# A change to a kernel

A Trainium2 kernel in Tile for eight cores. Each change is traced through the code before it is run; then its result is given, and at the end why.

## The inputs

From the reference program:

~~~python
D_MODEL = 1024
BATCH = 1
SEQ = 256
DEPTH = 1
MEM_LEN = 256
D_RNN = D_MODEL
LRU_HEADS = 16
LRU_HEAD_DIM = D_RNN // LRU_HEADS
LRU_CONV = 4
LRU_C = 8.0
D_CONV = D_MODEL
CONF_KERNEL = 31
N_BRANCH = 2
D_IN = 2 * D_RNN + 2 * D_CONV + N_BRANCH * D_MODEL
XA_HEADS = 4
XA_HEAD_DIM = D_MODEL // XA_HEADS
N_EXPERTS = 32
TOP_K = 4
D_EXPERT = D_MODEL
SWIGLU_ALPHA = 1.702
SWIGLU_LIMIT = 7.0
MOE_BLOCK = 256
NORM_EPS = 1e-5
kernel_name = "hybrid_rglru_conformer_xattn_moe_encoder"
~~~

The reference program's inputs, by name, type and shape, before any split over the cores:

~~~text
x: bfloat16 [1, 256, 1024]
mem: bfloat16 [1, 256, 1024]
norm_mix_g: bfloat16 [1, 1024]
w_in: bfloat16 [1, 1024, 6144]
b_branch_gate: bfloat16 [1, 2, 1024]
lru_conv_w: bfloat16 [1, 4, 1024]
lru_conv_b: bfloat16 [1, 1024]
lru_w_a: bfloat16 [1, 2, 16, 64, 64]
lru_b_a: bfloat16 [1, 2, 1024]
lru_w_i: bfloat16 [1, 2, 16, 64, 64]
lru_b_i: bfloat16 [1, 2, 1024]
lru_lambda: bfloat16 [1, 2, 1024]
w_rnn_out: bfloat16 [1, 1024, 1024]
conf_dw_w: bfloat16 [1, 31, 1024]
conf_dw_b: bfloat16 [1, 1024]
conf_ln_g: bfloat16 [1, 1024]
conf_ln_b: bfloat16 [1, 1024]
w_conf_out: bfloat16 [1, 1024, 1024]
w_out: bfloat16 [1, 1024, 1024]
norm_xa_g: bfloat16 [1, 1024]
norm_mem_g: bfloat16 [1, 1024]
xa_w_q: bfloat16 [1, 1024, 1024]
xa_w_kv: bfloat16 [1, 1024, 2048]
xa_w_o: bfloat16 [1, 1024, 1024]
norm_ffn_g: bfloat16 [1, 1024]
router_w: bfloat16 [1, 1024, 32]
router_b: bfloat16 [1, 32]
exp_w_up: bfloat16 [1, 32, 1024, 2048]
exp_b_up: bfloat16 [1, 32, 2048]
exp_w_down: bfloat16 [1, 32, 1024, 1024]
exp_b_down: bfloat16 [1, 32, 1024]
final_norm_g: bfloat16 [1024]
~~~

## The kernel

This version passes the check below. Parts that the changes do not touch are left out, as marked.

~~~python
import concourse.bass as bass
from concourse import mybir
BF = mybir.dt.bfloat16
F32 = mybir.dt.float32
I32 = mybir.dt.int32
AF = mybir.ActivationFunctionType
ALU = mybir.AluOpType
AX = mybir.AxisListType
ALL = ("core_a", "core_b", "hbm")
RG = [list(range(8))]
EPS = 1e-5
DEBUG = ""
NRING = 6
SLOT = 4096
NTMP = 10
CAP = 64
def input_shard_spec():
    col = (None, None, ALL)
    return {
        "b_branch_gate": col,
        "lru_conv_w": col,
        "lru_conv_b": (None, ALL),
        "lru_w_a": (None, None, ALL, None, None),
        "lru_b_a": col,
        "lru_w_i": (None, None, ALL, None, None),
        "lru_b_i": col,
        "lru_lambda": col,
        "w_rnn_out": col,
        "conf_dw_w": col,
        "conf_dw_b": (None, ALL),
        "conf_ln_g": (None, ALL),
        "conf_ln_b": (None, ALL),
        "w_conf_out": col,
        "w_out": col,
        "norm_xa_g": (None, ALL),
        "xa_w_q": (None, None, ("core_a", "core_b")),
        "xa_w_o": col,
        "norm_ffn_g": (None, ALL),
        "router_w": (None, ALL, None),
        "exp_w_up": (None, ALL, None, None),
        "exp_b_up": (None, ALL, None),
        "exp_w_down": (None, ALL, None, None),
        "exp_b_down": (None, ALL, None),
        "final_norm_g": (ALL,),
    }
def kernel(tc, ins, outs):
    nc = tc.nc
    V, S, G, T = nc.vector, nc.scalar, nc.gpsimd, nc.tensor
    out = outs[0]
    def dep(a, b):
        tc.add_manual_dep(
            a.ins, b.ins.name,
            mybir.DependencyInfo(mybir.DependencyClass.Sync, mybir.DependencyReason.DATA),
            reason="bounded load queue")
    with tc.sbuf_pool(name="cst", bufs=1) as cp, tc.sbuf_pool(name="tmp", bufs=NTMP) as tp, tc.sbuf_pool(name="big", bufs=1) as bp:
        names = [0]
        def sb(shape, dt=F32, pool=cp):
            names[0] += 1
            return pool.tile(shape, dt, name=f"t{names[0]}")
        def tmp(shape, dt=F32):
            return tp.tile(shape, dt, name="tmp")
        def at(off, shape, dt=BF):
            names[0] += 1
            return bp.tile(shape, dt, name=f"b{names[0]}", offset=int(off))
        BX = 0
        M1 = [24832 + i * SLOT for i in range(9)]
        M2 = [24832 + (9 + i) * SLOT for i in range(7)]
        M3 = [24832 + (16 + i) * SLOT for i in range(4)]
        RS = [24832 + (20 + i) * SLOT for i in range(NRING)]
        M4 = [24832 + (20 + NRING + i) * SLOT for i in range(3)]
        st_sb, stg = sb([128, 4]), sb([128, 8, 4])
        yr, yrg = sb([128, 512], BF), at(M3[0], [128, 8, 512])
        sl, slg = [sb([128, 256], BF) for _ in range(2)], [at(M3[2 + a], [128, 8, 256]) for a in range(2)]
        x2p, x2g = [sb([128, 97]) for _ in range(2)], [sb([128, 8, 97]) for _ in range(2)]
        rec = [sb([128, 8, 128], BF) for _ in range(2)]
        x3p, x3g = [sb([128, 65]) for _ in range(2)], [sb([128, 8, 65]) for _ in range(2)]
        mgo, oo = ([sb([128, 256], BF) for _ in range(2)] for _ in range(2))
        x1p = at(BX + 20512, [128, 4, 2, 129], F32)
        ident = sb([128, 128], BF)
        G.memset(ident[:], 0.0)
        G.affine_select(out=ident[:], in_=ident[:], compare_op=ALU.not_equal, fill=1.0, base=0,
                        pattern=[[-1, 128]], channel_multiplier=1)
        mhalf = sb([128, 4])
        V.memset(mhalf[:], -0.5)
        pid = nc.sync.partition_id()
        xt = at(M1[3], [128, 2, 1024])
        nc.sync.dma_start(out=xt[:], in_=ins["x"][0].rearrange("(a p) f -> p a f", p=128))
        R0, R1, R2 = sb([8, 128], BF), sb([50, 128], BF), sb([7, 128], BF)
        row = {}
        n = 0
        for nm, ap, cnt, eng in (
            ("gmix", ins["norm_mix_g"][0].rearrange("(k p) -> k p", p=128), 8, R0),
            ("dw", ins["conf_dw_w"][0], 31, R1),
            ("cw", ins["lru_conv_w"][0], 4, R1), ("cb", ins["lru_conv_b"][:, :], 1, R1),
            ("lam", ins["lru_lambda"][0], 2, R1), ("ba", ins["lru_b_a"][0], 2, R1), ("bi", ins["lru_b_i"][0], 2, R1),
            ("gmem", ins["norm_mem_g"][0].rearrange("(k p) -> k p", p=128), 8, R1),
            ("db", ins["conf_dw_b"][:, :], 1, 0), ("lg", ins["conf_ln_g"][:, :], 1, 0),
            ("lb", ins["conf_ln_b"][:, :], 1, 0), ("bg", ins["b_branch_gate"][0], 2, 0),
            ("gxa", ins["norm_xa_g"][:, :], 1, 0), ("gff", ins["norm_ffn_g"][:, :], 1, 0),
        ):
            n = {"dw": 8, "db": 60}.get(nm, n)
            row[nm] = (n, cnt, ap)
            if eng:
                n0 = n - (0 if eng is R0 else 8)
                (G if nm in ("lam", "ba", "bi", "gmem") else S).dma_start(out=eng[n0:n0 + cnt, :], in_=ap)
            if nm == "cb":
                S.activation(sb([128, 1])[:], mhalf[:, 0:1], AF.Tanh)
            n += cnt
        def small(*nms):
            for nm in nms:
                n, c, ap = row[nm]
                nc.sync.dma_start(out=R2[n - 60:n - 60 + c, :], in_=ap)
        wbd = at(M1[6] + 8960, [128, 4, 128])
        G.memset(wbd[:], 0.0)
        def gatew(gi, nm):
            for h in range(2):
                nc.sync.dma_start(
                    out=wbd[h * 64:(h + 1) * 64, gi:gi + 2, h * 64:(h + 1) * 64],
                    in_=ins[nm][0, :, h].rearrange("z i j -> i z j"))
        wi = at(M1[0], [128, 6, 8, 128])
        wv_in = ins["w_in"][0].rearrange("(k p) (s f) -> p s k f", p=128, s=6)
        def load_wi(s):
            nc.sync.dma_start(out=wi[:, s], in_=wv_in[:, s, :, bass.ds(pid * 128, 128)])
# ... lines 124 to 136 left out
        def colw(nm, off, rows="(p k) f -> p k f"):
            t = at(off, [128, 8, 128])
            nc.sync.dma_start(out=t[:], in_=ins[nm][0].rearrange(rows, p=128))
            return t
        rw, rbr, fgr, bup, bdn = sb([128, 32], BF), sb([1, 32], BF), sb([1, 128], BF), sb([64, 128], BF), sb([4, 1024], BF)
# ... lines 142 to 154 left out
        wo = colw("xa_w_o", M2[4] + 2048, "(k p) f -> p k f")
        order = RS + [M1[3], M1[1], M1[6], M1[7], M1[8], M1[0], M2[0], M1[2], M1[4], M1[5]] + M3 + [M2[3], M2[5], M2[6], M2[1], M2[2]] + M4 + [M2[4]]
        sched = [("u", 0), ("u", 1), ("d", 0), ("u", 2), ("d", 1), ("u", 3), ("d", 2), ("d", 3)]
        bank = {"u": [[] for _ in range(4)], "d": [[] for _ in range(4)]}
        srcs = []
        for kind, e in sched:
            for k in range(8 if kind == "u" else 4):
                if kind == "u":
                    src = ins["exp_w_up"][0, e, k * 128:(k + 1) * 128, :]
                    srcs.append((kind, e, [src[:, 0:1024], src[:, 1024:2048]]))
                else:
                    src = ins["exp_w_down"][0, e, k * 256:(k + 1) * 256, :]
                    srcs.append((kind, e, [src[0:128, :], src[128:256, :]]))
        done, freed = [0], [0]
        def halves_to(n_, ins_=None):
            while done[0] < min(n_, 2 * len(srcs)):
                i, h = divmod(done[0], 2)
                kind, e, src = srcs[i]
                if h == 0:
                    bank[kind][e].append(at(order[i % len(order)], [128, 2, 1024]))
                d = nc.sync.dma_start(out=bank[kind][e][-1][:, h], in_=src[h])
                if ins_ is not None:
                    dep(d, ins_)
                done[0] += 1
        def burst(n_, ins_=None):
            halves_to(min(done[0] + n_, 2 * len(order)), ins_)
        def used():
            freed[0] += 1
            halves_to(2 * (freed[0] + len(order)))
        burst(14)
        identf = sb([128, 128])
        V.tensor_copy(identf[:], ident[:])
        tri = sb([128, 128], BF)
        G.memset(tri[:], 1.0)
        G.affine_select(out=tri[:], in_=tri[:], compare_op=ALU.is_ge, fill=0.0, base=0,
                        pattern=[[1, 128]], channel_multiplier=-1)
        io_i = sb([128, CAP], I32)
        G.iota(io_i[:], pattern=[[1, CAP]], base=1, channel_multiplier=0)
        onesb = sb([128, 128], BF)
        V.memset(onesb[:], 1.0)
        onesf = sb([128, 128])
        V.memset(onesf[:], 1.0)
        iot = sb([128, CAP], BF)
        V.tensor_copy(iot[:], io_i[:])
        vpad = sb([128, 2, 286], BF)
        V.memset(vpad[:], 0.0)
        xpad = sb([128, 2, 259], BF)
        V.memset(xpad[:], 0.0)
        mg, og = ([at(M + a * SLOT, [128, 8, 256]) for a in range(2)] for M in (BX, BX + 8192))
        x1g = at(BX + 16384, [128, 8, 129], F32)
        cc_cm = tc.collective(replica_groups=RG, sems=15,
                              shared_outs=[t[:] for t in (stg, yrg, *slg, *mg, x1g, *og, *x2g, *rec, *x3g)])
        cc = cc_cm.__enter__()
        sem = list(cc.sems)
        H = [slice(a * 128, (a + 1) * 128) for a in range(2)]
        def split(dst, src):
            S.copy(dst[:, 0], src)
            return V.tensor_tensor(dst[:, 1], src, dst[:, 0], op=ALU.subtract)
        DEAL = "R (j k) f -> S (R j) k f"
        def gather(dst, src, pattern="R p f -> S p R f"):
            s = sem.pop()
            dst = dst[:]
            inc = cc.remote_dma_broadcast_einops(dst, src[:], remote_sem=s, repeat=pattern, sizes={"k": 8} if pattern is DEAL else None)
            cc.wait_inc(s, inc, acquire=[dst])
        def pow_m05(dst, src, n_):
            G.tensor_tensor(dst, src, mhalf[:, 0:n_], op=ALU.pow)
        def rstd_of(ss, n_=2):
            t = sb([128, n_])
            r = sb([128, n_])
            V.tensor_scalar(t[:], ss, 1.0 / 1024, EPS, op0=ALU.mult, op1=ALU.add)
            pow_m05(r[:], t[:], n_)
            return r
        fin_dbg = []
        psU_cm = tc.psum_pool(name="psU", bufs=1)
# ... lines 229 to 231 left out
        def ps(shape, dt=F32):
            return pp.tile(shape, dt, name="ps")
        def mm(o, l, r, i, n_):
            T.matmul(o, l, r, start=(i == 0), stop=(i == n_ - 1))
        wrm = sb([128, 512], BF)
        V.memset(wrm[:], 0.0)
        pw = ps([128, 512])
        vec = sb([128, 96])
        def rows(R, n, lo):
            p = ps([128, n], BF)
            T.transpose(p[:], R[:], ident[0:n, 0:n])
            V.tensor_copy(vec[:, lo:lo + n], p[:])
        def vc(nm, i=0, w=1):
            return vec[:, row[nm][0] + i:row[nm][0] + i + w]
        hvec = sb([128, 96])
        def hv(nm, i=0, w=1):
            return hvec[:, row[nm][0] + i:row[nm][0] + i + w]
# ... lines 249 to 252 left out
        def prep_vectors():
            V.tensor_scalar(hident[:], ident[:], 0.5, None, op0=ALU.mult)
            V.tensor_copy(vecb[:, 0:58], vec[:, 0:58])
            V.tensor_scalar(hvec[:, 0:58], vec[:, 0:58], 0.5, None, op0=ALU.mult)
            d0 = row["dw"][0] + 16
            G.tensor_tensor(dg[:, 16:31], hident[:].unsqueeze(1).to_broadcast([128, 15, 128]),
                            vecb[:, d0:d0 + 15].unsqueeze(2).to_broadcast([128, 15, 128]), op=ALU.mult)
        def taps(js):
            for j in js:
                V.tensor_scalar(dg[:, j], hident[:], vc("dw", j), None, op0=ALU.mult)
        def taps4():
            V.tensor_tensor(dg[:, 31:35], identf[:].unsqueeze(1).to_broadcast([128, 4, 128]),
                            vc("cw", 0, 4).unsqueeze(2).to_broadcast([128, 4, 128]), op=ALU.mult)
# ... lines 266 to 284 left out
        def prep_rows():
            pb = ps([128, 160])
            T.matmul(pb[:, 0:32], onesb[0:1, :], rbr[:], start=True, stop=True)
            T.matmul(pb[:, 32:160], onesb[0:1, :], fgr[:], start=True, stop=True)
            V.tensor_copy(bro[:], pb[:])
            V.tensor_copy(rwf[:], rw[:])
        def norm_stats(src):
            ss = sb([128, 2])
            junk, jv = tmp([128, 1024], BF), tmp([128, 1024], BF)
            V.tensor_tensor_reduce(out=jv[:], in0=src[:, 1], in1=src[:, 1], scale=1.0, scalar=0.0, op0=ALU.mult, op1=ALU.add, accum_out=ss[:, 1:2])
            S.activation(junk[:], src[:, 0], AF.Square, accum_out=ss[:, 0:1])
            return ss
        def norm_T(src, bs):
            pq = {b: ps([128, 2, 256], BF) for b in bs}
            for b in bs:
                for i in range(2):
                    for a in range(2):
                        k = 2 * b + i
                        T.transpose(pq[b][:, i, a * 128:(a + 1) * 128], src[:, a, k * 128:(k + 1) * 128], ident[:])
            return pq
        def norm_split(pq, gname, o):
            for b in pq:
                for i in range(2):
                    S.activation(o[:, 2 * b + i, 0], pq[b][:, i], AF.Copy, scale=vc(gname, 2 * b + i))
                for i in range(2):
                    kk = 2 * b + i
                    V.scalar_tensor_tensor(o[:, kk, 1], pq[b][:, i], vc(gname, kk), o[:, kk, 0], op0=ALU.mult, op1=ALU.subtract)
        def bcast_rows(cols):
            w = cols.shape[1]
            p = ps([128, w * 128])
            for j in range(w):
                T.matmul(p[:, j * 128:(j + 1) * 128], cols[:, j:j + 1].to_broadcast([128, 128]), identf[:], start=True, stop=True)
            return p
        ET = mybir.EngineType
# ... lines 319 to 323 left out
        def warm(n):
            p = pu2.tile([128, 512], F32, name="pu")
            for _ in range(n):
                T.matmul(p[:], wrm[:, 0:128], wrm[:], start=True, stop=True)
# ... lines 328 to 345 left out
        def zacc(p, s, lo=0, hi=16):
            for i in range(lo, hi):
                mm(p[:], wi[:, s, i // 2], hT[:, i // 2, i % 2], i, 16)
        def zout(p):
            o = tmp([128, 256])
            V.tensor_tensor(o[:], p[:], rbc[:], op=ALU.mult)
            return o
# ... lines 353 to 377 left out
        def conv(lo, hi):
            for j in range(lo, hi):
                mm(pc[:], dg[:, j // 2], vpad[:, j % 2, j // 2:j // 2 + 256], j, 62)
# ... lines 381 to 398 left out
        V.tensor_tensor_reduce(out=mjunk[:], in0=memt[:, 0], in1=memt[:, 0], scale=1.0, scalar=0.0, op0=ALU.mult, op1=ALU.add, accum_out=ssm[:, 0:1])
# ... lines 400 to 460 left out
        def keys(p, dt, lo, hi):
            for k in range(lo, hi):
                mm(p[:], wk[:, k // 2, dt * 128:(dt + 1) * 128], mT[:, k // 2, k % 2], k, 16)
        def values(mt):
            p = ps([128, 256])
            for k in range(16):
                mm(p[:], mT[:, k // 2, k % 2, mt * 128:(mt + 1) * 128], wv[:, k // 2], k, 16)
            return p
        def vout(mt, p):
            S.mul(Vm[:, mt], p[:], mr[:, mt:mt + 1])
# ... lines 471 to 492 left out
        def mm2(o, w, x, a=None):
            for k in range(16):
                c = (k % 2) * 256 if a is None else (k % 2) * 128
                mm(o[:], w[:, k // 2], x[:, k // 2, c:c + (256 if a is None else 128)], k, 16)
# ... lines 497 to 499 left out
        def merge(a):
            p = ps([128, 128])
            mm2(p, wcf, slg[a], a)
            V.scalar_tensor_tensor(tg1[:, H[a]], tg1[:, H[a]], 1.0, p[:], op0=ALU.add, op1=ALU.mult)
            V.tensor_tensor(tg0[:, H[a]], tg0[:, H[a]], tg1[:, H[a]], op=ALU.add)
            sent = split(mgo[a][:].rearrange("p (h t) -> p h t", h=2), tg0[:, H[a]])
            gather(mg[a], mgo[a], DEAL)
            return sent
# ... lines 508 to 528 left out
        inc = cc.remote_dma_broadcast_einops(x1g[:], x1p[:].rearrange("p j a c -> p (j a) c"), remote_sem=s_, rearrange="R p S c -> S p R c")
        cc.wait_inc(s_, inc, acquire=[x1g[:]])
        burst(12, sent)
        vout(0, values(0))
# ... lines 533 to 535 left out
        dri = sb([128, 128])
        V.tensor_reduce(t1[:], x1g[:, :, 128:129].rearrange("p r s -> p s r"), axis=AX.X, op=ALU.add)
        rs1 = rstd_of(t1[:], 1)
        V.tensor_scalar(sc1[:], rs1[:], 1.0 / 16, None, op0=ALU.mult)
        pq = [ps([128, 128]) for _ in range(2)]
        for dt in range(2):
            for k in range(16):
                mm(pq[dt][:], wq[:, k // 2, dt * 128:(dt + 1) * 128],
                   x1g[:, k // 2, (k % 2) * 64:(k % 2) * 64 + 64].bitcast(BF), k, 16)
            (S.copy if dt else V.tensor_copy)(q_t[:, dt], pq[dt][:])
        psc = ps([128, 256])
        for dt in range(2):
            mm(psc[:], q_t[:, dt], KT[:, dt], dt, 2)
        pv1 = values(1)
        V.tensor_reduce(mx[:], psc[:], axis=AX.X, op=ALU.max)
        V.scalar_tensor_tensor(nb[:], mx[:], -1.0, sc1[:], op0=ALU.mult, op1=ALU.mult)
        S.activation(Pf[:], psc[:], AF.Exp, scale=sc1[:], bias=nb[:], accum_out=sm[:])
        vout(1, pv1)
        V.reciprocal(ri[:], sm[:])
        V.tensor_scalar(dri[:], identf[:], ri[:], None, op0=ALU.mult)
        ppt = [ps([128, 128]) for _ in range(2)]
        for mt in range(2):
            T.matmul(ppt[mt][:], Pf[:, mt * 128:(mt + 1) * 128], dri[:], start=True, stop=True)
            (S.copy if mt else V.tensor_copy)(PT[:, mt], ppt[mt][:])
        for dt in range(2):
            po = ps([128, 128])
            for mt in range(2):
                mm(po[:], Vm[:, mt, dt * 128:(dt + 1) * 128], PT[:, mt], mt, 2)
            sent = split(oo[dt][:].rearrange("p (h t) -> p h t", h=2), po[:])
            gather(og[dt], oo[dt])
        burst(5, sent)
        warm(7)
        pw_ = [ps([128, 128]) for _ in range(2)]
        for dt in range(2):
            for a in range(2):
                for j in range(8):
                    mm(pw_[a][:], wo[:, j // 2 * 2 + dt], og[dt][:, j // 2 * 2 + a, (j % 2) * 128:(j % 2) * 128 + 128], dt * 8 + j, 16)
        x2T, xgf, xgb, sq2 = sb([128, 256]), tmp([128, 256]), sb([128, 256], BF), tmp([128, 256])
        for a in range(2):
# ... lines 575 to 578 left out
            pxl, ptx = ps([128, 33]), ps([128, 128], BF)
            T.matmul(pxl[:, 0:32], xgf[:, H[a]], rwf[:], start=True, stop=True)
            T.matmul(pxl[:, 32:33], sq2[:, H[a]], onesf[:, 0:1], start=True, stop=True)
            T.transpose(ptx[:], xgb[:, H[a]], ident[:])
            V.tensor_copy(x2p[a][:, 64:97], pxl[:])
            sent = V.tensor_copy(x2p[a][:, 0:64].bitcast(BF), ptx[:])
            gather(x2g[a], x2p[a])
        burst(2 * len(order), sent)
        pxt = ps([128, 2, 128])
        for a in range(2):
            T.transpose(pxt[:, a], x2T[:, H[a]], identf[:])
        x2tok = sb([128, 2, 128])
        S.copy(x2tok[:], pxt[:])
        lgt, m8, msk, ex = sb([128, 2, 32]), sb([128, 2, 8]), sb([128, 2, 32]), sb([128, 2, 32])
        nm, es, ei, rs2 = sb([128, 2]), sb([128, 2]), sb([128, 2]), [None] * 2
        gate, mo, gatef = sb([128, 2, 4], BF), sb([128, 2, 4], BF), sb([128, 2, 4])
        posm = sb([128, 2, 4])
        Sel, SelW = at(BX + 16384, [128, 2, 4, CAP]), at(BX + 17408, [128, 2, 4, CAP])
        hg = at(BX, [128, 8, 4 * CAP])
        pgat = [ps([128, 2, 4 * CAP]) for _ in range(4)]
        def route(a):
            s2, t2 = sb([128, 1]), sb([128, 32])
            V.tensor_reduce(s2[:], x2g[a][:, :, 96:97].rearrange("p r s -> p s r"), axis=AX.X, op=ALU.add)
            rs2[a] = rstd_of(s2[:], 1)
            V.tensor_reduce(t2[:], x2g[a][:, :, 64:96].rearrange("p r s -> p s r"), axis=AX.X, op=ALU.add)
            V.scalar_tensor_tensor(lgt[:, a], t2[:], rs2[a][:], rb, op0=ALU.mult, op1=ALU.add)
            V.max(m8[:, a], lgt[:, a])
            V.tensor_scalar(msk[:, a], lgt[:, a], m8[:, a, 3:4], None, op0=ALU.is_ge)
            V.tensor_copy(mo[:, a], msk[:, a, bass.ds(pidv * 4, 4)])
            ppos = ps([128, 4])
            if a:
                T.matmul(ppos[:], onesb[:], mo[:, 0], start=True, stop=False)
            T.matmul(ppos[:], tri[:], mo[:, a], start=(a == 0), stop=True)
            return ppos
        def select(a, es):
            for e in es:
                (G if a and e == 0 else V).tensor_scalar(Sel[:, a, e], iot[:], posm[:, a, e:e + 1], rs2[a][:], op0=ALU.is_equal, op1=ALU.mult)
        def pick(a):
            for k in range(8):
                T.matmul(pgat[k // 2][:, k % 2], x2g[a][:, k, 0:64].bitcast(BF), Sel[:, a].rearrange("p e c -> p (e c)"),
                         start=(a == 0 and k % 2 == 0), stop=(a == 1 and k % 2 == 1))
                if a and k % 2:
                    (V.tensor_copy if k % 4 == 1 else S.copy)(hg[:, k - 1:k + 1], pgat[k // 2][:])
        warm(7)
        pos0 = route(0)
        warm(3)
        V.tensor_tensor(posm[:, 0], pos0[:], mo[:, 0], op=ALU.mult)
        select(0, range(4))
        pick(0)
        warm(4)
        pos1 = route(1)
        warm(2)
        V.tensor_tensor(posm[:, 1], pos1[:], mo[:, 1], op=ALU.mult)
        select(1, range(4))
        pick(1)
        for a in range(2):
            V.tensor_scalar(nm[:, a:a + 1], m8[:, a, 0:1], -1.0, None, op0=ALU.mult)
            S.activation(ex[:, a], lgt[:, a], AF.Exp, bias=nm[:, a:a + 1])
        V.tensor_tensor(ex[:], ex[:], msk[:], op=ALU.mult)
        V.tensor_reduce(es[:], ex[:], axis=AX.X, op=ALU.add)
        V.reciprocal(ei[:], es[:])
        for a in range(2):
            V.tensor_scalar(gatef[:, a], ex[:, a, bass.ds(pidv * 4, 4)], ei[:, a:a + 1], None, op0=ALU.mult)
        V.tensor_copy(gate[:], gatef[:])
        for a in range(2):
            for e in range(4):
                V.tensor_scalar(SelW[:, a, e], iot[:], posm[:, a, e:e + 1], gatef[:, a, e:e + 1], op0=ALU.is_equal, op1=ALU.mult)
        order_cm.__exit__(None, None, None)
        pcnt, cmax, cmi, csum = ps([1, 8]), sb([1, 1]), sb([1, 1], I32), sb([1, 4])
        T.matmul(pcnt[:], onesb[:, 0:1], mo[:].rearrange("p a e -> p (a e)"), start=True, stop=True)
        V.tensor_copy(csum[:], pcnt[:, 0:4])
        V.tensor_tensor(csum[:], csum[:], pcnt[:, 4:8], op=ALU.add)
        V.tensor_reduce(cmax[:], csum[:], axis=AX.X, op=ALU.max)
        V.tensor_copy(cmi[:], cmax[:])
        gT, SWT = sb([4, 256], BF), at(BX + 18432, [128, 2, 256])
        def gate_T():
            pgt, psw = ps([4, 256], BF), ps([128, 2, 256], BF)
            for a in range(2):
                T.transpose(pgt[:, H[a]], gate[:, a], ident[:])
                for q in range(2):
                    T.transpose(psw[:, q, H[a]], SelW[:, a, 2 * q:2 * q + 2].rearrange("p e c -> p (e c)"), ident[:])
            V.tensor_copy(gT[:], pgt[:])
            S.copy(SWT[:], psw[:])
        acts = [None] * 4
        def up(e):
            pg = pu2.tile([128, 8, CAP], F32, name="pg")
            pu = pu2.tile([128, 8, CAP], F32, name="pu")
            def reg(f):
                return (pg if f < 8 else pu)[:, f % 8]
            for p, f in ((pg, 0), (pu, 8)):
                T.matmul(p[:], bup[:], ident[0:64, e * 16 + f:e * 16 + f + 8].unsqueeze(2).to_broadcast([64, 8, CAP]), start=True, stop=False)
            for k in range(8):
                w = wts[k][:].rearrange("p a b -> p (a b)")
                for f in range(16):
                    T.matmul(reg(f), w[:, f * 128:(f + 1) * 128], hg[:, k, e * CAP:(e + 1) * CAP], start=False, stop=(k == 7 and f % 8 == 7))
                used()
            g1, th, u1, t1_ = (tmp([128, 8, CAP]) for _ in range(4))
            if e < 3:
                act = acts[e] = tmp([128, 8, CAP], BF)[:]
            else:
                acts[e] = at(BX + 20480, [128, 8, 2 * CAP])
                act = acts[e][:, :, CAP:2 * CAP]
                G.memset(acts[e][:, :, 0:CAP], 0.0)
            V.tensor_scalar(g1[:], pg[:], 7.0, None, op0=ALU.min)
            S.activation(th[:], g1[:], AF.Tanh, scale=0.851)
            V.tensor_scalar(u1[:], pu[:], 7.0, -7.0, op0=ALU.min, op1=ALU.max)
            V.scalar_tensor_tensor(t1_[:], th[:], 1.0, g1[:], op0=ALU.add, op1=ALU.mult)
            V.scalar_tensor_tensor(act, u1[:], 1.0, t1_[:], op0=ALU.add, op1=ALU.mult)
        ysb = at(BX + 4096, [128, 8, 2, CAP])
        def down(e):
            py = pb2.tile([128, 8, CAP], F32, name="py")
            for f in range(8):
                w = wts[f // 2][:, f % 2]
                for c in range(8):
                    T.matmul(py[:, c], w[:, c * 128:(c + 1) * 128], acts[e][:, f], start=(f == 0 and c == 0), stop=(f == 7 and c == 7))
                if f % 2:
                    used()
            V.tensor_scalar(ysb[:, :, e % 2], py[:], 0.5, None, op0=ALU.mult)
        def add(y, w, last=False):
            for a in range(2):
                for h in range(2):
                    T.matmul(acc[a][h][:], w[:, H[a]], y[:, h * 512:(h + 1) * 512], start=False, stop=last)
        def combine():
            pt = pb2.tile([128, 8, 128], BF, name="pt")
            for c in range(8):
                T.transpose(pt[:, c], ysb[:, c].rearrange("p e s -> p (e s)"), ident[:])
            y = at(BX + 8192, [128, 1024])
            S.copy(y[:], pt[:].rearrange("p c s -> p (c s)"))
            return y
        y23 = at(BX + 10240, [128, 1024])
        def rows_2():
            pt = pb2.tile([64, 8, 128], BF, name="pt")
            for c in range(8):
                T.transpose(pt[:, c], ysb[:, c, 0], ident[:])
            S.copy(y23[0:64, :], pt[:].rearrange("p c s -> p (c s)"))
        def down_3():
            pl = [pu2.tile([128, 512], F32, name=nm) for nm in ("pg", "pu")]
            for f in range(8):
                w = wts[f // 2][:, f % 2]
                for h in range(2):
                    T.matmul(pl[h][:], acts[3][:, f], w[:, h * 512:(h + 1) * 512], start=(f == 0), stop=(f == 7))
                if f % 2:
                    used()
            S.mul(y23[64:128, 0:512], pl[0][64:128, :], 0.5)
            V.tensor_scalar(y23[64:128, 512:1024], pl[1][64:128, :], 0.5, None, op0=ALU.mult)
            add(y23, SWT[:, 1], True)
        def overflow():
            most = nc.values_load(cmi[0:1, 0:1], min_val=0, max_val=256, skip_runtime_bounds_check_because="a count of 256 tokens")
            sel, selw, swt = (at(BX + i * 512, [p, 256]) for i, p in ((0, 128), (1, 128), (2, CAP)))
            hx, actx, aT = at(BX + 1536, [128, 8, CAP]), at(BX + 2560, [CAP, 1024]), at(BX + 12288, [128, 8, CAP])
            yx = at(BX + 8192, [CAP, 1024])
            brow = at(BX + 13312, [1, 2048])
            def bank4(shape, dt=F32):
                return [pool.tile(shape, dt, name=nm) for pool, nm in ((pu2, "pg"), (pu2, "pu"), (pb2, "py"), (pb2, "pt"))]
            with tc.If(most > CAP, preferred_fallthrough_block=False):
                with tc.For_i(0, 3, 1):
                    V.tensor_scalar(posm[:], posm[:], -float(CAP), None, op0=ALU.add)
                    with tc.For_i(0, 4, 1) as e:
                        w = [at(order[i], [128, 2, 1024]) for i in range(12)]
                        for k in range(8):
                            nc.sync.dma_start(out=w[k][:].rearrange("p a b -> p (a b)"),
                                              in_=ins["exp_w_up"][0, bass.ds(e, 1), k * 128:(k + 1) * 128, :].rearrange("o p f -> p (o f)"))
                        for k in range(4):
                            nc.sync.dma_start(out=w[8 + k][:],
                                              in_=ins["exp_w_down"][0, bass.ds(e, 1), k * 256:(k + 1) * 256, :].rearrange("o (a p) f -> p (o a) f", p=128))
                        nc.sync.dma_start(out=brow[:], in_=ins["exp_b_up"][0, bass.ds(e, 1), :])
                        pick_, _, _, pT = bank4([128, 512])
                        pT = pT[:].bitcast(BF)
                        for a in range(2):
                            c = slice(a * CAP, (a + 1) * CAP)
                            V.tensor_scalar(sel[:, c], iot[:], posm[:, a, bass.ds(e, 1)], rs2[a][:], op0=ALU.is_equal, op1=ALU.mult)
                            V.tensor_scalar(selw[:, c], iot[:], posm[:, a, bass.ds(e, 1)], gatef[:, a, bass.ds(e, 1)], op0=ALU.is_equal, op1=ALU.mult)
                            T.transpose(pT[0:CAP, H[a]], selw[:, c], ident[:])
                            for k in range(8):
                                T.matmul(pick_[:, k * CAP:(k + 1) * CAP], x2g[a][:, k, 0:64].bitcast(BF), sel[:, c],
                                         start=(a == 0 and k == 0), stop=(a == 1 and k == 7))
                        V.tensor_copy(hx[:], pick_[:].rearrange("p (k c) -> p k c", k=8))
                        V.tensor_copy(swt[:], pT[0:CAP, 0:256])
                        pz = bank4([CAP, 512])
                        for q in range(4):
                            T.matmul(pz[q][:], onesb[0:1, 0:CAP], brow[:, q * 512:(q + 1) * 512], start=True, stop=False)
                        for k in range(8):
                            for q in range(4):
                                T.matmul(pz[q][:], hx[:, k], w[k][:].rearrange("p a b -> p (a b)")[:, q * 512:(q + 1) * 512], start=False, stop=(k == 7))
                        for h in range(2):
                            g1, th, u1, t1_ = (tmp([CAP, 512]) for _ in range(4))
                            V.tensor_scalar(g1[:], pz[h][:], 7.0, None, op0=ALU.min)
                            S.activation(th[:], g1[:], AF.Tanh, scale=0.851)
                            V.tensor_scalar(u1[:], pz[2 + h][:], 7.0, -7.0, op0=ALU.min, op1=ALU.max)
                            V.scalar_tensor_tensor(t1_[:], th[:], 1.0, g1[:], op0=ALU.add, op1=ALU.mult)
                            V.scalar_tensor_tensor(actx[:, h * 512:(h + 1) * 512], u1[:], 1.0, t1_[:], op0=ALU.add, op1=ALU.mult)
                        pa, p0, p1, _ = bank4([128, 512])
                        pa = pa[:].bitcast(BF)
                        for f in range(8):
                            T.transpose(pa[:, f * CAP:(f + 1) * CAP], actx[:, f * 128:(f + 1) * 128], ident[0:CAP, 0:CAP])
                        V.tensor_copy(aT[:], pa[:, 0:8 * CAP].rearrange("p (f c) -> p f c", f=8))
                        for f in range(8):
                            for h, p in enumerate((p0, p1)):
                                T.matmul(p[0:CAP, :], aT[:, f], w[8 + f // 2][:, f % 2, h * 512:(h + 1) * 512], start=(f == 0), stop=(f == 7))
                        for h, p in enumerate((p0, p1)):
                            V.tensor_scalar(yx[:, h * 512:(h + 1) * 512], p[0:CAP, :], 0.5, None, op0=ALU.mult)
                        add(yx, swt)
        for kind, e in sched:
            wts = bank[kind][e]
            if kind == "u":
                up(e)
                if e == 0:
                    gate_T()
                    psA_cm.__exit__(None, None, None)
                    psB_cm = tc.psum_pool(name="psB", bufs=1, reuse_waits="tile")
                    pb2 = psB_cm.__enter__()
                    acc = [[pb2.tile([128, 512], F32, name=f"acc{a}{h}") for h in range(2)] for a in range(2)]
            elif e < 3:
                down(e)
                if e == 0:
                    for a in range(2):
                        for h in range(2):
                            T.matmul(acc[a][h][:], gT[:, H[a]], bdn[:, h * 512:(h + 1) * 512], start=True, stop=False)
                if e == 1:
                    y01 = combine()
                if e == 2:
                    rows_2()
                    add(y01, SWT[:, 0])
            else:
                overflow()
                order_cm = tc.manual_schedule(engines={ET.PE, ET.DVE, ET.Activation, ET.Pool})
                order_cm.__enter__()
                epst, dum = sb([128, 1]), sb([128, 1])
                V.memset(epst[:], EPS)
                S.activation(dum[:], posm[:, 0, 0:1], AF.Copy)
                S.activation(dum[:], epst[:], AF.Sqrt)
                down_3()
        part = [at(BX + 4096 + a * 2048, [128, 1024]) for a in range(2)]
        ot = [at(BX + a * 2048, [128, 1024]) for a in range(2)]
        x3, ss3, jk, t3 = sb([128, 2, 128]), sb([128, 2]), sb([128, 128]), sb([128, 2])
        for a in range(2):
            S.copy(part[a][:, 0:512], acc[a][0][:])
            V.tensor_copy(part[a][:, 512:1024], acc[a][1][:])
            sm_ = sem.pop()
            inc = cc.remote_dma_broadcast_einops(rec[a][:], part[a][:], remote_sem=sm_, rearrange="R p (S c) -> S p R c")
            cc.wait_inc(sm_, inc, acquire=[rec[a][:]])
        pwm = pb2.tile([128, 512], F32, name="py")
        for _ in range(8):
            T.matmul(pwm[:], wrm[:, 0:128], wrm[:], start=True, stop=True)
        for a in range(2):
            pf = pu2.tile([128, 128], F32, name="pg" if a else "pu")
            for r in range(8):
                mm(pf[:], ident[:], rec[a][:, r], r, 8)
            V.tensor_tensor(x3[:, a], pf[:], x2tok[:, a], op=ALU.add)
            S.activation(jk[:], x3[:, a], AF.Square, accum_out=x3p[a][:, 64:65])
            V.tensor_tensor(x3p[a][:, 0:64].bitcast(BF), x3[:, a], fg, op=ALU.mult)
            gather(x3g[a], x3p[a])
        for a in range(2):
            V.tensor_reduce(t3[:, a:a + 1], x3g[a][:, :, 64:65].rearrange("p r s -> p s r"), axis=AX.X, op=ALU.add)
            S.activation(t3[:, a:a + 1], t3[:, a:a + 1], AF.Sqrt, scale=1.0 / 1024, bias=epst[:])
            V.reciprocal(t3[:, a:a + 1], t3[:, a:a + 1])
            V.tensor_scalar(ot[a][:].rearrange("p (r c) -> p r c", r=8), x3g[a][:, :, 0:64].bitcast(BF), t3[:, a:a + 1], None, op0=ALU.mult)
        for a in range(2):
            (S if a else nc.sync).dma_start(out=out[0, a * 128:(a + 1) * 128, :], in_=ot[a][:])
# ... lines 838 to 842 left out
~~~

## The check

Each version is built for the chip and then run in the instruction-level simulator with its race detector on. The run must end, and the outputs must be finite and agree with the reference within bounds. A version can fail by a data race, a semaphore race, a deadlock, NaN or inf, wrong values, a read of memory that it has not written, or a refusal by the build. The simulator fills memory that was never written with NaN and refuses most reads of bytes that still belong to an earlier tile. Tile gives a tile its slot at its first write; tiles of one tag take their slots in the order in which the code first writes them, while other ready work may be reordered; a deadlock over slots is found when the kernel is built. The race detector takes semaphore waits and drains, with what follows from them, as order. Queue order serves between TensorE's matmuls and transposes, except in the row-tile case below; on another engine it does not order a compute instruction's write after an earlier compute instruction's read, whatever the distance. It also counts as data races, when nothing orders them, two engines on one PSUM bank and 32-partition quadrant, reads included; two matmuls from different row tiles of one tiling mode into one bank and quadrant; and two Pool instructions in which different Q7 cores both read or both write the same 16 partitions, the cores being counted from each operand's start partition. A wait on an engine's compute instruction covers its earlier compute instructions. Most reads of SBUF or PSUM bytes last written under another tensor's name are refused, padding included.

## Change 1, to the kernel above

~~~diff
--- before.py
+++ after.py
@@ -10,10 +10,10 @@
 RG = [list(range(8))]
 EPS = 1e-5
 DEBUG = ""
-NRING = 6
+NRING = 8
 SLOT = 4096
 NTMP = 10
-CAP = 64
+CAP = 56
 def input_shard_spec():
     col = (None, None, ALL)
     return {
@@ -72,10 +72,9 @@
         yr, yrg = sb([128, 512], BF), at(M3[0], [128, 8, 512])
         sl, slg = [sb([128, 256], BF) for _ in range(2)], [at(M3[2 + a], [128, 8, 256]) for a in range(2)]
         x2p, x2g = [sb([128, 97]) for _ in range(2)], [sb([128, 8, 97]) for _ in range(2)]
-        rec = [sb([128, 8, 128], BF) for _ in range(2)]
-        x3p, x3g = [sb([128, 65]) for _ in range(2)], [sb([128, 8, 65]) for _ in range(2)]
+        x3p = [sb([128, 65]) for _ in range(2)]
         mgo, oo = ([sb([128, 256], BF) for _ in range(2)] for _ in range(2))
-        x1p = at(BX + 20512, [128, 4, 2, 129], F32)
+        x1p = at(BX + 20640, [128, 4, 2, 129], F32)
         ident = sb([128, 128], BF)
         G.memset(ident[:], 0.0)
         G.affine_select(out=ident[:], in_=ident[:], compare_op=ALU.not_equal, fill=1.0, base=0,
@@ -188,22 +187,30 @@
         G.memset(tri[:], 1.0)
         G.affine_select(out=tri[:], in_=tri[:], compare_op=ALU.is_ge, fill=0.0, base=0,
                         pattern=[[1, 128]], channel_multiplier=-1)
-        io_i = sb([128, CAP], I32)
-        G.iota(io_i[:], pattern=[[1, CAP]], base=1, channel_multiplier=0)
+        io_i = sb([128, 64], I32)
+        G.iota(io_i[:], pattern=[[1, 64]], base=1, channel_multiplier=0)
         onesb = sb([128, 128], BF)
         V.memset(onesb[:], 1.0)
         onesf = sb([128, 128])
         V.memset(onesf[:], 1.0)
-        iot = sb([128, CAP], BF)
+        iot = sb([128, 64], BF)
         V.tensor_copy(iot[:], io_i[:])
+        V.memset(iot[:, CAP:64], 1000.0)
         vpad = sb([128, 2, 286], BF)
         V.memset(vpad[:], 0.0)
         xpad = sb([128, 2, 259], BF)
         V.memset(xpad[:], 0.0)
-        mg, og = ([at(M + a * SLOT, [128, 8, 256]) for a in range(2)] for M in (BX, BX + 8192))
-        x1g = at(BX + 16384, [128, 8, 129], F32)
+        mg = [at(BX + a * SLOT, [128, 8, 256]) for a in range(2)]
+        ogs = at(BX + 8192, [128, 4160])
+        def place(o, n_, f32=False):
+            t = ogs[:, o:o + 8 * n_]
+            return (t.bitcast(F32) if f32 else t).rearrange("p (r c) -> p r c", r=8)
+        og = [place(a * 2048, 256) for a in range(2)]
+        rec = [place(a * 1024, 128) for a in range(2)]
+        x3g = [place(2048 + a * 1040, 130, True) for a in range(2)]
+        x1g = at(BX + 16512, [128, 8, 129], F32)
         cc_cm = tc.collective(replica_groups=RG, sems=15,
-                              shared_outs=[t[:] for t in (stg, yrg, *slg, *mg, x1g, *og, *x2g, *rec, *x3g)])
+                              shared_outs=[t[:] for t in (stg, yrg, *slg, *mg, x1g, ogs, *x2g)])
         cc = cc_cm.__enter__()
         sem = list(cc.sems)
         H = [slice(a * 128, (a + 1) * 128) for a in range(2)]
@@ -564,6 +571,14 @@
             sent = split(oo[dt][:].rearrange("p (h t) -> p h t", h=2), po[:])
             gather(og[dt], oo[dt])
         burst(5, sent)
+        pbu, pbd = ps([128, 64], BF), ps([128, 8, 4], BF)
+        bupc, bdnc, two3 = sb([128, 64]), sb([128, 8, 4]), sb([4, 128], BF)
+        T.transpose(pbu[:], bup[:], ident[0:64, 0:64])
+        for c in range(8):
+            T.transpose(pbd[:, c], bdn[:, c * 128:(c + 1) * 128], ident[0:4, 0:4])
+        V.tensor_copy(bupc[:], pbu[:])
+        V.tensor_copy(bdnc[:], pbd[:])
+        V.tensor_scalar(two3[:], identf[0:4, 3:4].to_broadcast([4, 128]), 2.0, None, op0=ALU.mult)
         warm(7)
         pw_ = [ps([128, 128]) for _ in range(2)]
         for dt in range(2):
@@ -591,9 +606,9 @@
         S.copy(x2tok[:], pxt[:])
         lgt, m8, msk, ex = sb([128, 2, 32]), sb([128, 2, 8]), sb([128, 2, 32]), sb([128, 2, 32])
         nm, es, ei, rs2 = sb([128, 2]), sb([128, 2]), sb([128, 2]), [None] * 2
-        gate, mo, gatef = sb([128, 2, 4], BF), sb([128, 2, 4], BF), sb([128, 2, 4])
+        mo, gatef = sb([128, 2, 4], BF), sb([128, 2, 4])
         posm = sb([128, 2, 4])
-        Sel, SelW = at(BX + 16384, [128, 2, 4, CAP]), at(BX + 17408, [128, 2, 4, CAP])
+        Sel, SelW = at(BX + 16512, [128, 2, 4, CAP]), at(BX + 17536, [128, 2, 4, 64])
         hg = at(BX, [128, 8, 4 * CAP])
         pgat = [ps([128, 2, 4 * CAP]) for _ in range(4)]
         def route(a):
@@ -612,7 +627,7 @@
             return ppos
         def select(a, es):
             for e in es:
-                (G if a and e == 0 else V).tensor_scalar(Sel[:, a, e], iot[:], posm[:, a, e:e + 1], rs2[a][:], op0=ALU.is_equal, op1=ALU.mult)
+                (G if a and e == 0 else V).tensor_scalar(Sel[:, a, e], iot[:, 0:CAP], posm[:, a, e:e + 1], rs2[a][:], op0=ALU.is_equal, op1=ALU.mult)
         def pick(a):
             for k in range(8):
                 T.matmul(pgat[k // 2][:, k % 2], x2g[a][:, k, 0:64].bitcast(BF), Sel[:, a].rearrange("p e c -> p (e c)"),
@@ -639,7 +654,6 @@
         V.reciprocal(ei[:], es[:])
         for a in range(2):
             V.tensor_scalar(gatef[:, a], ex[:, a, bass.ds(pidv * 4, 4)], ei[:, a:a + 1], None, op0=ALU.mult)
-        V.tensor_copy(gate[:], gatef[:])
         for a in range(2):
             for e in range(4):
                 V.tensor_scalar(SelW[:, a, e], iot[:], posm[:, a, e:e + 1], gatef[:, a, e:e + 1], op0=ALU.is_equal, op1=ALU.mult)
@@ -650,41 +664,43 @@
         V.tensor_tensor(csum[:], csum[:], pcnt[:, 4:8], op=ALU.add)
         V.tensor_reduce(cmax[:], csum[:], axis=AX.X, op=ALU.max)
         V.tensor_copy(cmi[:], cmax[:])
-        gT, SWT = sb([4, 256], BF), at(BX + 18432, [128, 2, 256])
+        SWT = at(BX + 18560, [128, 2, 256])
         def gate_T():
-            pgt, psw = ps([4, 256], BF), ps([128, 2, 256], BF)
+            psw = ps([128, 2, 256], BF)
             for a in range(2):
-                T.transpose(pgt[:, H[a]], gate[:, a], ident[:])
                 for q in range(2):
                     T.transpose(psw[:, q, H[a]], SelW[:, a, 2 * q:2 * q + 2].rearrange("p e c -> p (e c)"), ident[:])
-            V.tensor_copy(gT[:], pgt[:])
             S.copy(SWT[:], psw[:])
         acts = [None] * 4
+        def bias(e, f):
+            return bupc[:, e * 16 + f:e * 16 + f + 8].unsqueeze(2).to_broadcast([128, 8, CAP])
         def up(e):
             pg = pu2.tile([128, 8, CAP], F32, name="pg")
             pu = pu2.tile([128, 8, CAP], F32, name="pu")
             def reg(f):
                 return (pg if f < 8 else pu)[:, f % 8]
-            for p, f in ((pg, 0), (pu, 8)):
-                T.matmul(p[:], bup[:], ident[0:64, e * 16 + f:e * 16 + f + 8].unsqueeze(2).to_broadcast([64, 8, CAP]), start=True, stop=False)
             for k in range(8):
                 w = wts[k][:].rearrange("p a b -> p (a b)")
                 for f in range(16):
-                    T.matmul(reg(f), w[:, f * 128:(f + 1) * 128], hg[:, k, e * CAP:(e + 1) * CAP], start=False, stop=(k == 7 and f % 8 == 7))
+                    T.matmul(reg(f), w[:, f * 128:(f + 1) * 128], hg[:, k, e * CAP:(e + 1) * CAP], start=(k == 0 and f % 8 == 0), stop=(k == 7 and f % 8 == 7))
                 used()
             g1, th, u1, t1_ = (tmp([128, 8, CAP]) for _ in range(4))
             if e < 3:
                 act = acts[e] = tmp([128, 8, CAP], BF)[:]
             else:
-                acts[e] = at(BX + 20480, [128, 8, 2 * CAP])
-                act = acts[e][:, :, CAP:2 * CAP]
-                G.memset(acts[e][:, :, 0:CAP], 0.0)
-            V.tensor_scalar(g1[:], pg[:], 7.0, None, op0=ALU.min)
+                acts[e] = at(BX + 21632, [128, 8, 128])
+                act = acts[e][:, :, 64:64 + CAP]
+                G.memset(acts[e][:, :, 0:64], 0.0)
+                G.memset(acts[e][:, :, 64 + CAP:128], 0.0)
+            V.tensor_tensor(g1[:], pg[:], bias(e, 0), op=ALU.add)
+            V.tensor_scalar(g1[:], g1[:], 7.0, None, op0=ALU.min)
             S.activation(th[:], g1[:], AF.Tanh, scale=0.851)
-            V.tensor_scalar(u1[:], pu[:], 7.0, -7.0, op0=ALU.min, op1=ALU.max)
+            V.tensor_tensor(u1[:], pu[:], bias(e, 8), op=ALU.add)
+            V.tensor_scalar(u1[:], u1[:], 7.0, -7.0, op0=ALU.min, op1=ALU.max)
             V.scalar_tensor_tensor(t1_[:], th[:], 1.0, g1[:], op0=ALU.add, op1=ALU.mult)
             V.scalar_tensor_tensor(act, u1[:], 1.0, t1_[:], op0=ALU.add, op1=ALU.mult)
-        ysb = at(BX + 4096, [128, 8, 2, CAP])
+        ysb = at(BX + 4096, [128, 8, 2, 64])
+        G.memset(ysb[:, :, :, CAP:64], 0.0)
         def down(e):
             py = pb2.tile([128, 8, CAP], F32, name="py")
             for f in range(8):
@@ -693,19 +709,19 @@
                     T.matmul(py[:, c], w[:, c * 128:(c + 1) * 128], acts[e][:, f], start=(f == 0 and c == 0), stop=(f == 7 and c == 7))
                 if f % 2:
                     used()
-            V.tensor_scalar(ysb[:, :, e % 2], py[:], 0.5, None, op0=ALU.mult)
-        def add(y, w, last=False):
+            V.scalar_tensor_tensor(ysb[:, :, e % 2, 0:CAP], py[:], 0.5, bdnc[:, :, e:e + 1].to_broadcast([128, 8, CAP]), op0=ALU.mult, op1=ALU.add)
+        def add(y, w, first=False, last=False):
             for a in range(2):
                 for h in range(2):
-                    T.matmul(acc[a][h][:], w[:, H[a]], y[:, h * 512:(h + 1) * 512], start=False, stop=last)
+                    T.matmul(acc[a][h][:], w[:, H[a]], y[:, h * 512:(h + 1) * 512], start=first, stop=last)
         def combine():
             pt = pb2.tile([128, 8, 128], BF, name="pt")
             for c in range(8):
                 T.transpose(pt[:, c], ysb[:, c].rearrange("p e s -> p (e s)"), ident[:])
-            y = at(BX + 8192, [128, 1024])
+            y = at(BX + 6144, [128, 1024])
             S.copy(y[:], pt[:].rearrange("p c s -> p (c s)"))
             return y
-        y23 = at(BX + 10240, [128, 1024])
+        y23 = at(BX + 19584, [128, 1024])
         def rows_2():
             pt = pb2.tile([64, 8, 128], BF, name="pt")
             for c in range(8):
@@ -713,25 +729,27 @@
             S.copy(y23[0:64, :], pt[:].rearrange("p c s -> p (c s)"))
         def down_3():
             pl = [pu2.tile([128, 512], F32, name=nm) for nm in ("pg", "pu")]
+            for h in range(2):
+                T.matmul(pl[h][:], two3[:], bdn[:, h * 512:(h + 1) * 512], start=True, stop=False)
             for f in range(8):
                 w = wts[f // 2][:, f % 2]
                 for h in range(2):
-                    T.matmul(pl[h][:], acts[3][:, f], w[:, h * 512:(h + 1) * 512], start=(f == 0), stop=(f == 7))
+                    T.matmul(pl[h][:], acts[3][:, f], w[:, h * 512:(h + 1) * 512], start=False, stop=(f == 7))
                 if f % 2:
                     used()
             S.mul(y23[64:128, 0:512], pl[0][64:128, :], 0.5)
             V.tensor_scalar(y23[64:128, 512:1024], pl[1][64:128, :], 0.5, None, op0=ALU.mult)
-            add(y23, SWT[:, 1], True)
+            add(y23, SWT[:, 1], last=True)
         def overflow():
             most = nc.values_load(cmi[0:1, 0:1], min_val=0, max_val=256, skip_runtime_bounds_check_because="a count of 256 tokens")
             sel, selw, swt = (at(BX + i * 512, [p, 256]) for i, p in ((0, 128), (1, 128), (2, CAP)))
-            hx, actx, aT = at(BX + 1536, [128, 8, CAP]), at(BX + 2560, [CAP, 1024]), at(BX + 12288, [128, 8, CAP])
-            yx = at(BX + 8192, [CAP, 1024])
-            brow = at(BX + 13312, [1, 2048])
+            hx, actx, aT = at(BX + 1536, [128, 8, CAP]), at(BX + 2560, [CAP, 1024]), at(order[17], [128, 8, CAP])
+            yx = at(order[19], [CAP, 1024])
+            brow, brow2 = at(order[18], [1, 2048]), at(order[17] + 1024, [1, 1024])
             def bank4(shape, dt=F32):
                 return [pool.tile(shape, dt, name=nm) for pool, nm in ((pu2, "pg"), (pu2, "pu"), (pb2, "py"), (pb2, "pt"))]
             with tc.If(most > CAP, preferred_fallthrough_block=False):
-                with tc.For_i(0, 3, 1):
+                with tc.For_i(0, -(-256 // CAP) - 1, 1):
                     V.tensor_scalar(posm[:], posm[:], -float(CAP), None, op0=ALU.add)
                     with tc.For_i(0, 4, 1) as e:
                         w = [at(order[i], [128, 2, 1024]) for i in range(12)]
@@ -742,17 +760,19 @@
                             nc.sync.dma_start(out=w[8 + k][:],
                                               in_=ins["exp_w_down"][0, bass.ds(e, 1), k * 256:(k + 1) * 256, :].rearrange("o (a p) f -> p (o a) f", p=128))
                         nc.sync.dma_start(out=brow[:], in_=ins["exp_b_up"][0, bass.ds(e, 1), :])
+                        nc.sync.dma_start(out=brow2[:], in_=ins["exp_b_down"][0, bass.ds(e, 1), :])
+                        V.tensor_scalar(brow2[:], brow2[:], 2.0, None, op0=ALU.mult)
                         pick_, _, _, pT = bank4([128, 512])
                         pT = pT[:].bitcast(BF)
                         for a in range(2):
                             c = slice(a * CAP, (a + 1) * CAP)
-                            V.tensor_scalar(sel[:, c], iot[:], posm[:, a, bass.ds(e, 1)], rs2[a][:], op0=ALU.is_equal, op1=ALU.mult)
-                            V.tensor_scalar(selw[:, c], iot[:], posm[:, a, bass.ds(e, 1)], gatef[:, a, bass.ds(e, 1)], op0=ALU.is_equal, op1=ALU.mult)
+                            V.tensor_scalar(sel[:, c], iot[:, 0:CAP], posm[:, a, bass.ds(e, 1)], rs2[a][:], op0=ALU.is_equal, op1=ALU.mult)
+                            V.tensor_scalar(selw[:, c], iot[:, 0:CAP], posm[:, a, bass.ds(e, 1)], gatef[:, a, bass.ds(e, 1)], op0=ALU.is_equal, op1=ALU.mult)
                             T.transpose(pT[0:CAP, H[a]], selw[:, c], ident[:])
                             for k in range(8):
                                 T.matmul(pick_[:, k * CAP:(k + 1) * CAP], x2g[a][:, k, 0:64].bitcast(BF), sel[:, c],
                                          start=(a == 0 and k == 0), stop=(a == 1 and k == 7))
-                        V.tensor_copy(hx[:], pick_[:].rearrange("p (k c) -> p k c", k=8))
+                        V.tensor_copy(hx[:], pick_[:, 0:8 * CAP].rearrange("p (k c) -> p k c", k=8))
                         V.tensor_copy(swt[:], pT[0:CAP, 0:256])
                         pz = bank4([CAP, 512])
                         for q in range(4):
@@ -772,9 +792,11 @@
                         for f in range(8):
                             T.transpose(pa[:, f * CAP:(f + 1) * CAP], actx[:, f * 128:(f + 1) * 128], ident[0:CAP, 0:CAP])
                         V.tensor_copy(aT[:], pa[:, 0:8 * CAP].rearrange("p (f c) -> p f c", f=8))
+                        for h, p in enumerate((p0, p1)):
+                            T.matmul(p[0:CAP, :], onesb[0:1, 0:CAP], brow2[:, h * 512:(h + 1) * 512], start=True, stop=False)
                         for f in range(8):
                             for h, p in enumerate((p0, p1)):
-                                T.matmul(p[0:CAP, :], aT[:, f], w[8 + f // 2][:, f % 2, h * 512:(h + 1) * 512], start=(f == 0), stop=(f == 7))
+                                T.matmul(p[0:CAP, :], aT[:, f], w[8 + f // 2][:, f % 2, h * 512:(h + 1) * 512], start=False, stop=(f == 7))
                         for h, p in enumerate((p0, p1)):
                             V.tensor_scalar(yx[:, h * 512:(h + 1) * 512], p[0:CAP, :], 0.5, None, op0=ALU.mult)
                         add(yx, swt)
@@ -790,15 +812,11 @@
                     acc = [[pb2.tile([128, 512], F32, name=f"acc{a}{h}") for h in range(2)] for a in range(2)]
             elif e < 3:
                 down(e)
-                if e == 0:
-                    for a in range(2):
-                        for h in range(2):
-                            T.matmul(acc[a][h][:], gT[:, H[a]], bdn[:, h * 512:(h + 1) * 512], start=True, stop=False)
                 if e == 1:
                     y01 = combine()
                 if e == 2:
                     rows_2()
-                    add(y01, SWT[:, 0])
+                    add(y01, SWT[:, 0], first=True)
             else:
                 overflow()
                 order_cm = tc.manual_schedule(engines={ET.PE, ET.DVE, ET.Activation, ET.Pool})
~~~

### Trace

1. Hunks in order.
- Constants: `NRING` 6→8, `CAP` 64→56.
- `rec` and `x3g` leave the constant pool; `x1p` moves to 20640.
- `iot` stays 64 wide, with columns 56..63 set to 1000.
- `ogs` (one tile, 4160 bf16) now holds `og`, `rec` and `x3g`; `x1g` moves to 16512; `shared_outs` names `ogs`.
- New `pbu`, `pbd` (tag `ps`), `bupc`, `bdnc`, `two3`.
- `gate`, `gT`, `pgt` go; `Sel`, `SelW`, `SWT` move.
- `up` adds bias on Vector; `acts[3]` moves to 21632; `ysb` gets pad zeros.
- `down` adds bias; `add` gains `first`; `y`, `y23` move; `down_3` gets a bias matmul.
- `overflow`: new offsets, trip count, `brow2`.
- The `acc` start moves from e=0 to e=2.

2. The low region, in bytes. `mg` 0..8192. `ogs` 8192 + 8320 = 16512. `x1g` is 8·129·4 = 4128, ending at 20640. `x1p` is 4128, ending at 24768, below M1 at 24832. Later: `Sel` 16512 + 896 = 17408; `SelW` 17536 + 1024 = 18560; `SWT` to 19584; `y23` to 21632; `acts[3]` to 23680. `hg` 8·224·2 = 3584. `ysb` 4096..6144, `y01` 6144..8192. No live pair overlaps: `y23` and `acts[3]` lie over `x1g` and `x1p`, whose reads come earlier in the code. `part[1]` lies over `y01`, whose read is the `add` at e=2.

3. Views in `ogs`. `rec` takes elements 0..2048, `x3g[0]` 2048..3088, `x3g[1]` 3088..4128, within 4160. 1040 bf16 are 520 floats, 8 × 65, starting at byte 6176, a multiple of 4. All reads use the one tile's name, so no byte is read under another tensor's name. The last 32 elements are never read.

4. Can a peer write `rec` while this core still reads `og`? The readers are the `pw_` matmuls. Their results feed `xgf`, `pxl` and `x2p`, which `gather(x2g[a], x2p[a])` sends. A peer forms `part` from `acc`, which needs `hg`, hence `pick(1)` and both `x2g` arrivals from every core. `pw_[0]` and `pw_[1]` together cover all `og` reads, and each goes into its own `x2p`. The chain of waits orders the second write. `x3g` is later still. Semaphores: 1+1+2+2+1+2+2+2+2 = 15, as reserved.

5. Weight slots. `order` is 8+10+4+5+3+1 = 31. Sources: u0 0..7, u1 8..15, d0 16..19, u2 20..27, d1 28..31, u3 32..39, d2 40..43, d3 44..47. Source 31 goes to slot 0 after `freed` = 1, when source 0 has been read; source 47 goes to slot 16. For the early bursts the longer ring only postpones use of the M slots: 14 halves fill RS[0..6].

6. Does `overflow` hit live weights? d3 sits in slots 13..16. The loop takes 0..11, then 17 (`aT` 896 bytes, `brow2` at 1024..3072), 18 (`brow`, 4096 bytes) and 19 (`yx`). Slots 17..19 held d0, spent long before. `actx` 2560..4608 laps `ysb`, whose last read is `rows_2`. Disjoint from everything still needed, `y23` and `ogs` included.

7. Transposed biases. `T.transpose(pbu[:], bup[:], ident[0:64, 0:64])` gives `bupc[m, e*16+f+j]`, the value the old `bup` matmul spread. `pbd[:, c]` gets four bf16, 8 bytes at 8·c: whole aligned words, which the Trainium skill's PSUM page requires of 2-byte transposes. The bit clearing it describes is harmless since nothing accumulates there. Both are copied by Vector before use. Where `bup` and `bdn` are loaded is left out; their allocation stands before this point.

8. Extra `ps` tiles under the manual order: could `pbu` wait for a later reader? It follows the `po` pair; the tiles before it (`psc`, `pv1`, `ppt`, `po`) are all read by instructions already issued in code order. The next tiles, `pw_`, come after the two copies in code. The number of slots is left out, but for any two or more the reader precedes the reuse.

9. `up` without the bias matmul. k=0: f=0 starts `pg`, f=8 starts `pu`; f=1..7 find bits cleared over the whole bank and overwrite, as the PSUM page states. k=7, f=7 and 15 stop. 8·56·4 = 1792 bytes, one bank. `V.tensor_tensor(g1[:], pg[:], bias(e, 0), op=ALU.add)` has one PSUM input, so it is legal. The clamp still follows the bias. The five `tmp` tiles keep their first-write order.

10. Padding. `combine` reads all 64 slots of `ysb`; `G.memset(ysb[:, :, :, CAP:64], 0.0)` and `down`'s writes of 0:56 cover them. `acts[3]` gets 0..63 and 120..127 from Pool, 64..119 from Vector. `SelW` compares against 1000 in its pads, beyond any count of at most 256, so weights there are zero.

11. Down bias. `0.5*py + bdnc[:, :, e]`, weighted by the gate, replaces gate·bias. For e=3, `two3` holds 2 in row 3 only, so `pl` starts at 2·b3 and halves to b3. For overflow rounds `brow2` is doubled, then halved. Each selected token gets its bias once, because each round matches distinct positions. Rounds: ceil(256/56)−1 = 4, and 5·56 = 280 covers 256.

12. `acc`: the first write is now `add(y01, SWT[:, 0], first=True)`, before `overflow` and `down_3`, both with start false. Each of the four owns a bank. The K=4 or K=1 matmuls begin at row 0 like the rest, so no different row tile enters.

13. Space, with `gate` padded to 32: removed 4096 + 4160 + 32 + 512 = 8800; added 8192 + 256 + 128 + 256 = 8832. Growth is 32 bytes; the full total cannot be formed because some allocations are left out.

14. No fault is found. The riskiest access is the second remote write into `ogs`; `gather(x2g[a], x2p[a])`, on which `hg` and then `part` depend, closes it. What remains is the builder's treatment of views of one shared output, and the 32 bytes. The forecast is a pass.

Verdict before the run: it passes the check (chance of passing: 79 in 100).

### Result

The version passed the check.

## Why change 1 passed

A near version deadlocked:

~~~text
concourse.bass_interp.DeadlockException: Deadlock detected!
Tile b13_115 (needed by I-240, InstRemoteDMABroadcastHostgenTriggerAnt from kernel.py::208) is waiting for a slot of tag 'offset=12288 bytes=2048 bufs=1 align_bytes=32' of pool 'big' (bufs=1); live tiles on the bytes of that tag's free slots: b64_237.
Tile b14_116 (needed by I-240, InstRemoteDMABroadcastHostgenTriggerAnt from kernel.py::208) is waiting for a slot of tag 'offset=14336 bytes=2048 bufs=1 align_bytes=32' of pool 'big' (bufs=1); live tiles on the bytes of that tag's free slots: b64_237.
[cut]
~~~

From that version to this one (the hunks that bear on the fault; 3 others are left out):

~~~diff
--- before.py
+++ after.py
@@ -73,8 +73,7 @@
         sl, slg = [sb([128, 256], BF) for _ in range(2)], [at(M3[2 + a], [128, 8, 256]) for a in range(2)]
         x2p, x2g = [sb([128, 97]) for _ in range(2)], [sb([128, 8, 97]) for _ in range(2)]
-        rec = [at(BX + 12288 + a * 2048, [128, 8, 128]) for a in range(2)]
-        x3p, x3g = [sb([128, 65]) for _ in range(2)], [at(BX + o, [128, 8, 65], F32) for o in (8192, 22528)]
+        x3p = [sb([128, 65]) for _ in range(2)]
         mgo, oo = ([sb([128, 256], BF) for _ in range(2)] for _ in range(2))
-        x1p = at(BX + 20512, [128, 4, 2, 129], F32)
+        x1p = at(BX + 20640, [128, 4, 2, 129], F32)
         ident = sb([128, 128], BF)
         G.memset(ident[:], 0.0)
@@ -202,8 +201,15 @@
         xpad = sb([128, 2, 259], BF)
         V.memset(xpad[:], 0.0)
-        mg, og = ([at(M + a * SLOT, [128, 8, 256]) for a in range(2)] for M in (BX, BX + 8192))
-        x1g = at(BX + 16384, [128, 8, 129], F32)
+        mg = [at(BX + a * SLOT, [128, 8, 256]) for a in range(2)]
+        ogs = at(BX + 8192, [128, 4160])
+        def place(o, n_, f32=False):
+            t = ogs[:, o:o + 8 * n_]
+            return (t.bitcast(F32) if f32 else t).rearrange("p (r c) -> p r c", r=8)
+        og = [place(a * 2048, 256) for a in range(2)]
+        rec = [place(a * 1024, 128) for a in range(2)]
+        x3g = [place(2048 + a * 1040, 130, True) for a in range(2)]
+        x1g = at(BX + 16512, [128, 8, 129], F32)
         cc_cm = tc.collective(replica_groups=RG, sems=15,
-                              shared_outs=[t[:] for t in (stg, yrg, *slg, *mg, x1g, *og, *x2g, *rec, *x3g)])
+                              shared_outs=[t[:] for t in (stg, yrg, *slg, *mg, x1g, ogs, *x2g)])
         cc = cc_cm.__enter__()
         sem = list(cc.sems)
@@ -713,8 +719,8 @@
             for c in range(8):
                 T.transpose(pt[:, c], ysb[:, c].rearrange("p e s -> p (e s)"), ident[:])
-            y = at(BX + 8192, [128, 1024])
+            y = at(BX + 6144, [128, 1024])
             S.copy(y[:], pt[:].rearrange("p c s -> p (c s)"))
             return y
-        y23 = at(BX + 10240, [128, 1024])
+        y23 = at(BX + 19584, [128, 1024])
         def rows_2():
             pt = pb2.tile([64, 8, 128], BF, name="pt")
@@ -739,5 +745,5 @@
             sel, selw, swt = (at(BX + i * 512, [p, 256]) for i, p in ((0, 128), (1, 128), (2, CAP)))
             hx, actx, aT = at(BX + 1536, [128, 8, CAP]), at(BX + 2560, [CAP, 1024]), at(order[17], [128, 8, CAP])
-            yx = at(BX + 8192, [CAP, 1024])
+            yx = at(order[19], [CAP, 1024])
             brow, brow2 = at(order[18], [1, 2048]), at(order[17] + 1024, [1, 1024])
             def bank4(shape, dt=F32):
~~~

The easiest place to break was laying `rec` and `x3g` on the bytes of `og`.

In the near version these were separate tiles. `rec` sat at 12288 and 14336, inside `og[1]`, which began at 8192 + 4096 = 12288 and ran to 16384. One `x3g` sat at 8192, on `og[0]`. All of them stood in `shared_outs`.

The message says `rec`'s tiles, b13 and b14, were needed by I-240, a broadcast from the collective, while b64 held the bytes of both. b64 is likely `og[1]`, the 4096-byte tile there. I-240 is no gather: the message places it at line 208, which by the numbers of the hunk above is `cc = cc_cm.__enter__()` in the near version. So the broadcast issued on entering the collective needs slots for the shared tiles, even those whose data arrives much later, and two of them on the same bytes cannot both get one. That rule is read from the message.

The passing version declares one tile, `ogs = at(BX + 8192, [128, 4160])`, takes all three as views through `place`, and lists only `ogs` in `shared_outs`. The tiles that had lain there, `y`, `y23` and `yx`, move off it, since `ogs` is in use until the end.

Reuse inside `ogs` is then ordered by data: `x2g` must arrive from every core before `hg`, and so before any `part` is sent. In the kernel before the change, `rec` and `x3g` had bytes of their own in the `cst` pool.

On a chip. No chip run of this version is shown, and a pass in the simulator leaves that open.

The trace in hindsight. The forecast was right. Steps 2 to 4 decided it: the byte map, the single tile's name, and the chain from `x2g` to `part`. The recount agrees: 16512, 20640, 24768, 23680, 31 slots, 15 semaphores, 8800 against 8832.

The trace did not say why one tile was needed: separate shared tiles on shared bytes would have blocked at the collective's entry. It left this as a doubt in step 14, "the builder's treatment of views of one shared output". The pass settles that doubt and the 32 bytes.

Step 4's link from `pw_` to `xgf` and `x2p` rests on left-out lines, as do the slot count of step 8 and the loads of `bup` and `bdn` in step 7.

To carry over. When buffers in `shared_outs` are moved onto each other's bytes, check that they are views of one declared tile, since entering the collective can need the slots of shared tiles long before their data comes. Then check that a chain of waits separates the last read of the old view from the peers' write to the new one.
